# A change to a kernel

A Trainium2 kernel in raw Bass for eight cores. Each change is traced through the code before it is run; then its result is given, and at the end why.

## The inputs

From the reference program:

~~~python
D_MODEL = 1024
BATCH = 1
SEQ = 2048
DEPTH = 2
DEC_BATCH = 8
DEC_SEQ = 8
PAST_LEN = 8192
PAGE_SIZE = 128
SB_HEADS = 8
SB_HEAD_DIM = 64
SB_WIDTH = SB_HEADS * SB_HEAD_DIM
SB_BLOCK = 128
SB_BIAS_INIT = -6.0
GDN_HEADS = 4
GDN_DK = 128
GDN_DV = 128
GDN_QK_WIDTH = GDN_HEADS * GDN_DK
GDN_V_WIDTH = GDN_HEADS * GDN_DV
GDN_QKV_WIDTH = 2 * GDN_QK_WIDTH + GDN_V_WIDTH
GDN_CONV = 4
GDN_CHUNK = 64
SC_WIDTH = D_MODEL
SC_CONV = 3
AB_IN_COLS = 4 * SB_WIDTH + GDN_QKV_WIDTH + GDN_V_WIDTH + 2 * GDN_HEADS
AB_MIX_WIDTH = SB_WIDTH + GDN_V_WIDTH
L_AB = (DEPTH + 1) // 2
L_C = DEPTH // 2
NORM_EPS = 1e-6
kernel_name = "stickbreak_gdn_shortconv_hybrid_step"
_drawn_inputs = setup_inputs
def setup_inputs(seed: int = 0) -> dict:
    key = jax.random.key(seed)
    ks = jax.random.split(key, 24)
    f32 = jnp.float32
    n_pages = PAST_LEN // PAGE_SIZE
    n_used = DEC_BATCH * n_pages
    n_pool = n_used + max(1, n_used // 4)
    page_table = jax.random.permutation(ks[0], n_pool)[:n_used].reshape(DEC_BATCH, n_pages).astype(jnp.int32)
    dt = jnp.exp(jax.random.uniform(ks[1], (L_AB, GDN_HEADS), f32, np.log(1e-3), np.log(1e-1)))
    return {
        "x_prompt": jax.random.normal(ks[2], (BATCH, SEQ, D_MODEL), f32),
        "x_sample": jax.random.normal(ks[3], (DEC_BATCH, DEC_SEQ, D_MODEL), f32),
        "cache_sb_k": jax.random.normal(ks[4], (L_AB, n_pool, PAGE_SIZE, SB_HEADS, SB_HEAD_DIM), f32),
        "cache_sb_v": jax.random.normal(ks[5], (L_AB, n_pool, PAGE_SIZE, SB_HEADS, SB_HEAD_DIM), f32),
        "state_gdn": jax.random.normal(ks[6], (L_AB, DEC_BATCH, GDN_HEADS, GDN_DK, GDN_DV), f32) * GDN_DK ** -0.5,
        "state_gdn_conv": jax.random.normal(ks[7], (L_AB, DEC_BATCH, GDN_CONV - 1, GDN_QKV_WIDTH), f32),
        "state_sconv": jax.random.normal(ks[8], (L_C, DEC_BATCH, SC_CONV - 1, SC_WIDTH), f32),
        "page_table": page_table,
        "norm_w": 1.0 + 0.02 * jax.random.normal(ks[9], (DEPTH, D_MODEL), f32),
        "ab_w_in": jax.random.normal(ks[10], (L_AB, D_MODEL, AB_IN_COLS), f32) * D_MODEL ** -0.5,
        "ab_sb_bias": SB_BIAS_INIT + 0.5 * jax.random.normal(ks[19], (L_AB, SB_HEADS), f32),
        "ab_conv_w": jax.random.normal(ks[11], (L_AB, GDN_CONV, GDN_QKV_WIDTH), f32) * GDN_CONV ** -0.5,
        "ab_a_log": jnp.log(jax.random.uniform(ks[12], (L_AB, GDN_HEADS), f32, 1.0, 16.0)),
        "ab_dt_bias": dt + jnp.log(-jnp.expm1(-dt)),
        "ab_out_norm_w": 1.0 + 0.02 * jax.random.normal(ks[13], (L_AB, GDN_DV), f32),
        "ab_w_out": jax.random.normal(ks[14], (L_AB, AB_MIX_WIDTH, D_MODEL), f32) * AB_MIX_WIDTH ** -0.5,
        "sc_w_in": jax.random.normal(ks[15], (L_C, D_MODEL, 4 * SC_WIDTH), f32) * D_MODEL ** -0.5,
        "sc_conv_w": jax.random.normal(ks[16], (L_C, SC_CONV, SC_WIDTH), f32) * SC_CONV ** -0.5,
        "sc_w_out": jax.random.normal(ks[17], (L_C, SC_WIDTH, D_MODEL), f32) * SC_WIDTH ** -0.5,
        "final_norm_w": 1.0 + 0.02 * jax.random.normal(ks[18], (D_MODEL,), f32),
    }
def setup_inputs(seed=0):
    import zlib
    import numpy as np
    out = dict(_drawn_inputs(seed))
    spreads = {}
    factors = {'ab_sb_bias': 36.608,
     'ab_out_norm_w': 5.01,
     'final_norm_w': 8.407,
     'cache_sb_k': 8.0,
     'cache_sb_v': 8.0}
    for name, (base, spread) in spreads.items():
        noise = np.random.default_rng([zlib.crc32(name.encode()), seed]).standard_normal(out[name].shape)
        drawn = base * np.exp(spread * noise) if base else spread * noise
        out[name] = jnp.asarray(drawn.astype(out[name].dtype))
    for name, factor in factors.items():
        out[name] = (out[name] * factor).astype(out[name].dtype)
    return out
~~~

## The kernel

This version passes the check below. Parts that the changes do not touch are left out, as marked.

~~~python
from contextlib import ExitStack
import numpy as np
import concourse.bass as bass
from concourse import mybir
F32 = mybir.dt.float32
F32R = mybir.dt.float32r
I32 = mybir.dt.int32
ACT = mybir.ActivationFunctionType
ALU = mybir.AluOpType
P = 128
D = 1024
KC = D // P
NCORE = 8
SEQ = 2048
OWN = SEQ // NCORE
TS = 8
HALO = 8
T = SEQ + TS
WIN0 = SEQ - OWN - HALO
WQ = OWN + HALO
WIN = WQ + TS
EPS = 1e-6
SBH, SBD = 8, 64
SBW = SBH * SBD
GH = 4
PAGE = 128
NPAGE = 64
BA = 2 * GH
VB = SBW + BA
GDN_TAPS, SC_TAPS = 4, 3
GW = 412
# ... lines 32 to 34 left out
class Stage:
    def __init__(self, nc, name):
        self.nc, self.name, self.ctx, self.sems = nc, name, ExitStack(), []
# ... lines 38 to 43 left out
    def sb(self, name, shape, dt=F32):
        return self.ctx.enter_context(self.nc.sbuf_tensor(f"{self.name}_{name}", shape, dt))
    def psum(self, name, shape):
        return self.ctx.enter_context(self.nc.psum_tensor(f"{self.name}_{name}", shape, F32))
    def sem(self, name):
        self.sems.append(self.nc.alloc_semaphore(f"{self.name}_{name}"))
        return self.sems[-1]
    def block(self):
# ... lines 52 to 54 left out
def rows_and_split(nc, name, src, w_dram, w_rows_dram, xh, xl, rstd, raw, dst, stored, next_w):
    NX, NB, NRAW = 2, 4, 4
# ... lines 57 to 60 left out
    W = widths[-1]
# ... lines 62 to 65 left out
    with Stage(nc, name) as st:
        x = st.sb("x", [P, NX, KC, W])
        sq = st.sb("sq", [P, KC, W])
        total = st.sb("total", [P, 2, W])
# ... lines 70 to 76 stand in the diff
        acc = st.psum("acc", [P, NB, 512])
        w_in, const_set = st.sem("w_in"), st.sem("const_set")
        x_in = [st.sem(f"x_in{b}") for b in range(NX)]
        raw_in = [st.sem(f"raw_in{b}") for b in range(NRAW)]
        w_rounded, reduced = st.sem("w_rounded"), st.sem("reduced")
        w_split = [st.sem(f"w_split_{s}") for s in ("dve", "pool")]
        squared, row_summed, row_logs, row_set = (st.sem(s) for s in ("squared", "row_summed", "row_logs", "row_set"))
        summed, logged, factor_set = st.sem("summed"), st.sem("logged"), st.sem("factor_set")
        rounded, split_off = st.sem("rounded"), st.sem("split_off")
# ... lines 86 to 92 stand in the diff
                if n >= NX:
                    sp.wait_ge(split_off, (n - NX + 1) * KC)
                    sp.wait_ge(squared, n - NX + 1)
                sp.dma_start(x[:, n % NX, :, 0:widths[n]], by_chunk(src)[:, :, groups[n]]).then_inc(x_in[n % NX], 16)
            def load_weights(c):
                if c >= NRAW:
                    sp.wait_ge(*is_split(c - NRAW))
                sp.dma_start(raws[c % NRAW], w_rows_dram[:, c]).then_inc(raw_in[c % NRAW], 16)
# ... lines 101 to 122 left out
        def subtract_weights(eng, c):
            eng.wait_ge(w_rounded, c + 1)
            eng.tensor_tensor(lo[:, c], raws[c % NRAW], hi[:, c].bitcast(F32), ALU.subtract).then_inc(w_split[c % 2], 1)
        @block.gpsimd
        def _(pool):
            def reduce(n):
                pool.wait_ge(squared, n + 1)
                if n >= 2:
                    pool.wait_ge(summed, n - 1)
                for half in (4, 2):
                    pool.tensor_tensor(sq[:, 0:half, 0:widths[n]], sq[:, 0:half, 0:widths[n]],
                                       sq[:, half:2 * half, 0:widths[n]], ALU.add)
                    pool.drain()
                pool.tensor_tensor(total[:, n % 2, 0:widths[n]], sq[:, 0, 0:widths[n]], sq[:, 1, 0:widths[n]], ALU.add
                                   ).then_inc(reduced, 1)
            subtract_weights(pool, 1)
            subtract_weights(pool, 3)
            reduce(0)
            subtract_weights(pool, 5)
            subtract_weights(pool, 7)
            for n in range(1, NG):
                reduce(n)
# ... lines 145 to 150 left out
        def _(act):
# ... lines 152 to 171 left out
            def row(b):
# ... lines 173 to 202 left out
        def _(pe):
            pe.wait_ge(const_set, 2)
            def sums(n):
                pe.wait_ge(reduced, n + 1)
                b = batch_of[n]
                at = groups[n].start - groups[batches[b][0]].start
# ... lines 209 to 238 left out
        def _(dve):
            dve.memset(eps[:], EPS).then_inc(const_set, 1)
            dve.memset(mean[:], 1.0 / D).then_inc(const_set, 1)
            def subtract_x(n):
                for c in range(KC):
                    dve.wait_ge(rounded, n * KC + c + 1)
                    dve.scalar_tensor_tensor(xl[:, c, groups[n]], x[:, n % NX, c, 0:widths[n]], w[:, c:c + 1],
                                             xh[:, c, groups[n]].bitcast(F32), ALU.mult, ALU.subtract).then_inc(split_off, 1)
            dve.wait_ge(w_in, 16)
            subtract_x(0)
            subtract_weights(dve, 0)
            subtract_weights(dve, 2)
            subtract_x(1)
            subtract_weights(dve, 4)
            subtract_weights(dve, 6)
            for j in range(NJ):
                if j + 2 < NG:
                    subtract_x(j + 2)
                o, i = out_ready(dve, j, 1)
                dve.wait_ge(factor_set, j + 1)
                dve.tensor_scalar(o, i, factor[:, j:j + 1], None, ALU.mult).then_inc(dve_out, 1)
                if j == NG - 4:
                    next_w.subtract(dve, 0)
# ... lines 262 to 267 left out
        mm = pe.matmul(out, w_lo(c), x_hi(c), start=False, stop=(n == KC - 1))
    return mm
class Weights:
    def __init__(self, nc, w_dram, raw, hi, lo, loaded, rounded, ready):
        self.nc, self.w_dram, self.raw, self.hi, self.lo = nc, w_dram, raw, hi, lo
        self.loaded, self.rounded, self.ready, self.used = loaded, rounded, ready, None
        self.raws, self.splits = len(raw), len(hi)
    @classmethod
    def of_stage(cls, st, w_dram, raws, splits, used):
        raw = st.sb("w_raw", [P, raws, KC, P])
        hi, lo = (st.sb(s, [P, splits, KC, P], F32R) for s in ("w_hi", "w_lo"))
        tiles = lambda t: [t[:, n] for n in range(t.shape[1])]
        w = cls(st.nc, w_dram, tiles(raw), tiles(hi), tiles(lo), [st.sem(f"w_loaded{b}") for b in range(raws)],
# ... lines 281 to 285 left out
    def load(self, sp, n):
        if n >= self.raws:
            sp.wait_ge(self.ready, n - self.raws + 1)
        sp.dma_start(self.raw[n % self.raws], self.w_dram[n]).then_inc(self.loaded[n % self.raws], 16)
    def round(self, eng, n):
        eng.wait_ge(self.loaded[n % self.raws], n // self.raws * 16 + 16)
# ... lines 292 to 294 left out
        copy(self.hi[n % self.splits], self.raw[n % self.raws]).then_inc(self.rounded, 1)
    def subtract(self, eng, n):
        eng.wait_ge(self.rounded, n + 1)
        eng.tensor_tensor(self.lo[n % self.splits], self.raw[n % self.raws],
                          self.hi[n % self.splits].bitcast(F32), ALU.subtract).then_inc(self.ready, 1)
    def product(self, pe, out, n, xh, xl, cols, x_split=None, order=range(KC)):
# ... lines 301 to 303 left out
def convolve(dve, parts, w, taps):
    for i in range(taps):
        for y, x in parts:
            v = x[:, i:i + y.shape[-1]]
            if i == 0:
                ins = dve.tensor_scalar(y, v, w[:, 0:1], None, ALU.mult)
            else:
                ins = dve.scalar_tensor_tensor(y, v, w[:, i:i + 1], y, ALU.mult, ALU.add)
        if i < taps - 1:
# ... lines 313 to 319 stand in the diff
    wide = lambda n: len(blocks[n][1]) > 1
    kind = lambda n: blocks[n][2]
# ... lines 322 to 324 left out
    nth = lambda of, n: of.index(n) + 1
# ... lines 326 to 332 left out
    def sums_behind(n, m):
        if n - 2 not in normed:
            return []
        count, last = len(blocks[n - 2][1]), len(blocks[n][1]) - 1
        return [g for g in range(count) if min(g + 1, last) == m]
    with Stage(nc, name) as st:
# ... lines 339 to 341 left out
            w.add_split(*(st.sb(f"{s}{n}", [P, KC, P], F32R)[:] for s in ("w_hi", "w_lo")))
# ... lines 343 to 349 stand in the diff
        acc = st.psum("acc", [P, NB, 512])
        ss = st.psum("ss", [P, 2, 512])
        const_set, par_in = st.sem("const_set"), st.sem("par_in")
# ... lines 353 to 359 stand in the diff
        def buffer(n):
            at = same(n).index(n)
            b, of = (y_wide, wide_stored) if wide(n) else (y_short, short_stored)
            return b[:, at % len(of), 0:width[n]], of[at % len(of)], at // len(of) * 16
        @block.sync
        def _(sp):
            def store(n):
# ... lines 367 to 372 stand in the diff
                if n + AHEAD < NBLK:
                    w.load(sp, n + AHEAD)
                if 1 <= n <= NBLK:
                    if kind(n - 1) == "plain":
                        sp.wait_ge(copied, first_item[n])
                        store(n - 1)
                    elif kind(n - 1) != "qk":
                        sp.wait_ge(activated, nth(silu, n - 1))
                        store(n - 1)
                if n - 3 in normed:
                    sp.wait_ge(scaled, sums_before[n - 3] + len(blocks[n - 3][1]))
                    store(n - 3)
            sp.wait_ge(tail_out, len(conv))
            sp.dma_start(tail_dram, tail[:]).then_inc(tail_stored, 16)
            sp.wait_ge(tail_stored, 16)
            for n in range(NBLK):
# ... lines 389 to 394 stand in the diff
            def sum_of(n, m):
                k, g = sums_before[n] + m, parts(n)[m]
# ... lines 397 to 403 stand in the diff
                for k in range(first_item[n], first_item[n + 1]):
                    if k >= NB:
                        pe.wait_ge(copied, k - NB + 1)
                    g = items[k][1]
                    w.product(pe, acc[:, k % NB, 0:g.stop - g.start], n, xh, xl, g).then_inc(product, 1)
                    for m in sums_behind(n, k - first_item[n]):
                        sum_of(n - 2, m)
        @block.scalar
        def _(act):
            act.wait_ge(const_set, 2)
# ... lines 414 to 435 stand in the diff
                if n - 2 in normed:
                    roots(n - 2)
                if n + AHEAD < NBLK:
                    w.round(act, n + AHEAD)
                if n in silu:
                    y, _, _ = buffer(n)
                    if n in conv:
                        act.wait_ge(convolved, nth(conv, n))
                    else:
                        act.wait_ge(copied, first_item[n + 1])
                    nc.scalar.activation(y, y, ACT.Silu).then_inc(activated, 1)
                if n in normed:
                    act.wait_ge(activated, nth(silu, n))
                    for m in range(min(2, len(parts(n)))):
                        square(n, m)
        @block.vector
        def _(dve):
            dve.memset(ones[:], 1.0).then_inc(const_set, 1)
            dve.memset(eps[:], EPS).then_inc(const_set, 1)
# ... lines 455 to 462 left out
            def copy(n, k, to):
                g = items[k][1]
                at = g.start - cols[n].start
                dve.wait_ge(product, k + 1)
                dve.tensor_tensor(to[:, at:at + g.stop - g.start], acc[:, k % NB, 0:g.stop - g.start], rstd[:, g], ALU.mult
                                  ).then_inc(copied, 1)
            def scale_behind(n, m):
                for at in sums_behind(n, m):
# ... lines 471 to 477 stand in the diff
                y, _, _ = buffer(n)
# ... lines 479 to 485 left out
                else:
                    i = blocks[n][4]
                    prompt, taps = width[n] - TS, par[:, i, H:]
                    early = parts(n)[-1].start
# ... lines 490 to 494 left out
                    if early:
                        dve.drain()
                        convolve(dve, [(y[:, 0:early], x[:, 0:H + early])], taps, GDN_TAPS)
                    copy(n, ks[-1], x[:, H:])
                    dve.drain()
                    dve.tensor_copy(xs[:, H:], x[:, H + prompt:H + prompt + TS])
                    dve.drain()
                    dve.tensor_copy(tail[:, i, 0:H], x[:, prompt:prompt + H])
                    dve.tensor_copy(tail[:, i, H:], xs[:, TS:]).then_inc(tail_out, 1)
                    convolve(dve, [(y[:, early:prompt], x[:, early:H + prompt]), (y[:, prompt:prompt + TS], xs)],
                             taps, GDN_TAPS).then_inc(convolved, 1)
                    dve.drain()
                    scale_behind(n, len(ks) - 1)
                    if n + AHEAD < NBLK:
                        w.subtract(dve, n + AHEAD)
def constants():
# ... lines 511 to 531 stand in the diff
    NB = NFULL + 1
    PART = 4
    N = NPAIR * NB
    STEPS = [(i, b) for g in range(0, NPAIR, 2) for b in reversed(range(NB)) for i in (g, g + 1)]
    with Stage(nc, name) as st:
        q_raw, q = (st.sb(s, [P, NPAIR, WQ]) for s in ("q_raw", "q"))
# ... lines 538 to 555 stand in the diff
        totals, plus, carried, weights = (st.sem(s) for s in ("totals", "plus", "carried", "weights"))
        used, gated, stored = st.sem("used"), st.sem("gated"), st.sem("stored")
        block = st.block()
        FIRST = NFULL - PART
        SPLIT = 113
        def where(s):
            i, b = STEPS[s]
            at = b * KB - WIN0
# ... lines 564 to 566 left out
        def load_keys(eng, i, late):
            rows = slice(i * P, (i + 1) * P)
            if late:
                eng.dma_start(k[:, i, NFULL, 1:REST + 1], k_dram[rows, NFULL * KB:SEQ - 1]).then_inc(k_in[i][0], 16)
            blocks = slice(FIRST, NFULL) if late else slice(0, FIRST)
            eng.dma_start(k[:, i, blocks, 1:], k_dram[rows, blocks.start * KB:blocks.stop * KB].rearrange("d (b k) -> d b k", k=KB)
                          ).then_inc(k_in[i][int(not late)], 16)
        def load_values(eng, i, late):
            cols = slice(i * P, (i + 1) * P)
            rows = lambda b, n: bass.AP(vb_dram.tensor, (b * KB - 1) * VB + cols.start, [[VB, P], [KB * VB, n], [1, P]])
            if late:
                eng.dma_start(v[0:REST + 1, i, NFULL], vb_dram[NFULL * KB - 1:SEQ - 1, cols]).then_inc(v_in[i][0], 16)
                eng.dma_start(v[:, i, FIRST:NFULL], rows(FIRST, PART)).then_inc(v_in[i][0], 16)
                return
            eng.dma_start(v[:, i, 1:FIRST], rows(1, FIRST - 1)).then_inc(v_in[i][1], 16)
            for at, to in ((1, SPLIT), (SPLIT, P)):
                eng.dma_start(v[at:to, i, 0], vb_dram[at - 1:to - 1, cols]).then_inc(v_in[i][1], 16)
        @block.sync
# ... lines 585 to 597 stand in the diff
                sync.dma_start(gate[:, i], win_dram[(Z0 + i) * P:(Z0 + i + 1) * P, 0:WQ]).then_inc(gate_in[i], 16)
            for late in (True, False):
                for i in range(2, NPAIR):
                    load_keys(sync, i, late)
                    load_values(sync, i, late)
# ... lines 603 to 608 stand in the diff
            pool.memset(k[:, :, :, 0:1], 0.0)
            pool.memset(total[:], 0.0)
            pool.drain()
            pool.sem_inc(zeros_set, 1)
            for g in range(0, NPAIR, 2):
                for n in range(2):
                    for i in (g, g + 1):
                        pool.wait_ge(v_in[i][n], (32, 48)[n])
# ... lines 617 to 625 stand in the diff
                pe.wait_ge(q_scaled, i + 1)
                if b == NFULL:
# ... lines 628 to 631 left out
                    pe.wait_ge(weights, s - 2)
                    pe.wait_ge(totals, totals_by(s))
# ... lines 634 to 645 stand in the diff
                    if d > c:
                        mm = pe.matmul(z[0:rows, s % 3, h, c:d], ident[0:rows, 0:rows], masked[0:rows, m:m + d - c],
                                       start=False, stop=True, skip_group_check=True)
                mm.then_inc(carried, 1)
            def apply(s):
                i, b, rows, c, _, _ = where(s)
# ... lines 652 to 670 left out
        def _(act):
            act.dma_start(q_raw[:, 1], win_dram[(Q0 + 1) * P:(Q0 + 2) * P, 0:WQ]).then_inc(q_in[1], 16)
            load_keys(act, 1, True)
            load_values(act, 1, True)
            nc.scalar.preload_act_table_set("natural_log_exp_and_others")
            def weigh(s):
                _, _, rows, c, _, _ = where(s)
                act.wait_ge(carried, s + 1)
                if s >= 3:
                    act.wait_ge(used, s - 2)
                nc.scalar.activation(a[0:rows, s % 3, :, c:], z[0:rows, s % 3, :, c:WQ], ACT.Exp).then_inc(weights, 1)
            for s in range(N + 1):
                if s < N:
                    _, _, rows, c, _, _ = where(s)
                    t_s = t[0:rows, s % 2, :, c:]
                    act.wait_ge(scores, s + 1)
                    if s >= 2:
                        act.wait_ge(plus, s - 1)
                    nc.scalar.activation(t_s, z[0:rows, s % 3, :, c:WQ], ACT.Exp).then_inc(exps, 1)
                    act.wait_ge(exps, s + 1)
                    nc.scalar.activation(t_s, t_s, ACT.Ln, bias=1.0).then_inc(logs, 1)
                if s >= 1:
# ... lines 693 to 720 stand in the diff
            def gate_pair(i):
                dve.wait_ge(used, N // 2 * (i // 2) + 2 * NB - 1 + i % 2)
                dve.wait_ge(gate_in[i], 16)
                dve.tensor_tensor(o[:, i], out[:, i % 2, 0:WQ], gate[:, i], ALU.mult).then_inc(gated, 1)
            scale(0)
            scale(1)
            dve.wait_ge(zeros_set, 1)
            for s in range(N):
                i, b, rows, c, d, m = where(s)
# ... lines 730 to 740 left out
                sp_s = sp[0:rows, s % 3, :, c:]
                dve.wait_ge(logs, s + 1)
                if s >= 3:
# ... lines 744 to 749 stand in the diff
                                      .to_broadcast([rows, 2, d - c]), ALU.mult)
                    dve.drain()
# ... lines 752 to 757 left out
def head_constants():
    r = np.arange(2 * SBH * TS)[:, None]
    half, head, query = r // 32 % 2, r % 32 // TS, r % TS
# ... lines 761 to 763 left out
    return np.repeat(np.arange(P, dtype=np.int32)[:, None], NPAGE, 1)
BLK = 32
PER = P // BLK
HALF = P // 2
def gdn_and_pages(nc, name, kv_dram, q_dram, vb_dram, win_dram, rate_dram, out_w_dram, consts, same_block_dram, state_dram,
# ... lines 769 to 773 left out
    ALL = NCH + 1
    FIRST_OUT = WIN0 // P
    GROUP = P // (H * PER)
    NGROUP = NCH // GROUP
# ... lines 778 to 782 left out
    before = lambda j, n=1: ORDER[ORDER.index(j) - n] if ORDER.index(j) >= n else None
    out_before = lambda j: outs[outs.index(j) - 1] if outs.index(j) else None
    NP = 4
    NX = NPAGE // NP
# ... lines 787 to 790 left out
    W = NP * HQ
    HALF_Q, VH = HQ // 2, SBW // 2
# ... lines 793 to 836 left out
    blocks, solved, solved_t = (nc.dram_tensor(f"{name}_{s}", (NGROUP * P, BLK * BLK), F32, kind="Internal").ap()
# ... lines 838 to 840 left out
    def block_rows(m, j, d):
        rows = m[j * H * PER:(j + 1) * H * PER].rearrange("(h d) (i c) -> d i h c", d=PER, c=BLK)
# ... lines 843 to 846 left out
    with Stage(nc, name) as st:
# ... lines 848 to 854 left out
        beta, g, tmp, log_beta, minus_gc, gc, gcb, k_scale, to_last, eg_last = (st.sb(s, [P, ALL, H]) for s in (
            "beta", "g", "tmp", "log_beta", "minus_gc", "gc", "gcb", "k_scale", "to_last", "eg_last"))
        ss, rstd = (st.sb(s, [P, H]) for s in ("ss", "rstd"))
        ones, eps = st.sb("ones", [P, P]), st.sb("eps", [P, 1])
        ident_r = st.sb("ident_r", [P, P], F32R)
        from_here, later = (next_w.hi[0][:, n * KC // 2:(n + 1) * KC // 2] for n in range(2))
# ... lines 861 to 870 left out
        ev, vb, kd = mat("ev"), mat("vb"), mat("kd")
# ... lines 872 to 874 left out
        pages, row = (st.sb(s, [P, NPAGE], I32) for s in ("pages", "row"))
        index = pages
# ... lines 877 to 881 left out
        bias = st.sb("bias", [1, SBH])
        bias_rows = st.sb("bias_rows", [P, 1])
# ... lines 884 to 896 left out
        const_in, ba_in, state_in, const_set = (st.sem(s) for s in ("const_in", "ba_in", "state_in", "const_set"))
        zeros_set, zeros_y_set, cleared = st.sem("zeros_set"), st.sem("zeros_y_set"), st.sem("cleared")
# ... lines 899 to 909 left out
        table_in, proj_in, bias_in, late_in = (st.sem(s) for s in ("table_in", "proj_in", "bias_in", "late_in"))
# ... lines 911 to 915 left out
        absolute, shrunk, logs = st.sem("absolute"), st.sem("shrunk"), st.sem("logs")
        plus, summed, carried, weights, used = (st.sem(s) for s in ("plus", "summed", "carried", "weights", "used"))
        masked_out, head_picked, page_done = st.sem("masked_out"), st.sem("head_picked"), st.sem("page_done")
        block = st.block()
# ... lines 920 to 1037 left out
        def _(pool):
            def gather(x):
                if x >= NX:
                    return
                b = x % NBUF
                if x >= NBUF:
                    pool.wait_ge(used, x - NBUF + 1)
                for p in range(NP):
                    at = index[:, x * NP + p:x * NP + p + 1]
                    pool.indirect_dma_start(kvp[b][:, p], None, pool_dram, bass.IndirectOffsetOnAxis(ap=at, axis=0)
                                            ).then_inc(page_in[b], 16)
            pool.memset(kv[:, 4], 0.0).then_inc(zeros_set, 1)
            pool.wait_ge(indexed, 1)
            gather(0)
            for s in (y_s[:], y2[:], yt32[:], y[:], yt64[:], r32[:]):
                pool.memset(s, 0.0)
            pool.drain()
            pool.memset(r64[:], 0.0).then_inc(zeros_y_set, 1)
            for x in range(1, NBUF):
                gather(x)
            for step, j in STEPS:
                if step == "page_apply":
                    gather(j + NBUF)
# ... lines 1061 to 1399 left out
            dve.tensor_copy(ident_r[:], consts["ident"][:])
            dve.tensor_copy(from_here, four(consts["from_here"][:]))
            dve.tensor_copy(later, four(consts["later"][:]))
# ... lines 1403 to 1425 left out
                dve.tensor_scalar(s[:, NCH], s[:, NCH], consts["upto"][:, TS - 1:TS], None, ALU.mult)
# ... lines 1427 to 1446 left out
            dve.tensor_copy(mask_new[:].rearrange("k (n q) -> k n q", q=TS), each_head(consts["not_earlier"][0:TS, 0:TS]))
# ... lines 1448 to 1573 left out
def finish(nc, name, mix_dram, gate, w, x_dram, par_dram, norm1_dram, norm2_dram, y_dram, tail_dram,
# ... lines 1575 to 1577 left out
    NB = 6
    OUT0, SC, OUT1, NW = 0, KC, 5 * KC, 6 * KC
    AHEAD = 2
    with Stage(nc, name) as st:
# ... lines 1582 to 1586 left out
        mix = st.sb("mix", [P, KC - GH, WIN])
        h0, h1, h2, xn, sq = (full(s) for s in ("h0", "h1", "h2", "xn", "sq"))
        mix_hi, mix_lo, xn_hi, xn_lo, y_hi, y_lo = (full(s, F32R) for s in (
            "mix_hi", "mix_lo", "xn_hi", "xn_lo", "y_hi", "y_lo"))
        rstd = st.sb("rstd", [P, 2, WIN])
# ... lines 1592 to 1599 left out
        ss = st.psum("ss", [P, 2, 512])
        const_set, params_in, mix_in, h0_in = (st.sem(s) for s in ("const_set", "params_in", "mix_in", "h0_in"))
        mix_rounded, mix_split = st.sem("mix_rounded"), st.sem("mix_split")
        added, squared, summed, rstd_log, rstd_set = (st.sem(s) for s in (
            "added", "squared", "summed", "rstd_log", "rstd_set"))
        scaled, xn_rounded, xn_split = st.sem("scaled"), st.sem("xn_rounded"), st.sem("xn_split")
        u_out, gb_out, gz_out, cu_out = (st.sem(s) for s in ("u_out", "gb_out", "gz_out", "cu_out"))
        gated, y_rounded, y_split, tail_out = (st.sem(s) for s in ("gated", "y_rounded", "y_split", "tail_out"))
        block = st.block()
# ... lines 1609 to 1619 left out
        def _(sp):
            sp.dma_start(mix[:], by_chunk(mix_dram[0:SBW])).then_inc(mix_in, 16)
            sp.dma_start(h0[:], by_chunk(x_dram)).then_inc(h0_in, 16)
            sp.dma_start(par[:], par_dram).then_inc(params_in, 16)
            sp.dma_start(norm_w[:, 0], norm1_dram).then_inc(params_in, 16)
            sp.dma_start(norm_w[:, 1], norm2_dram).then_inc(params_in, 16)
            for n in range(w.raws, NW):
                w.load(sp, n)
            sp.wait_ge(tail_out, KC)
            sp.dma_start(tail_dram, tail[:]).then_inc(stored, 16)
            for c in range(KC):
                sp.wait_ge(scaled, KC + c + 1)
                sp.dma_start(y_dram[c * P:(c + 1) * P], xn[:, c]).then_inc(stored, 16)
            sp.wait_ge(stored, 16 * (1 + KC))
            sp.wait_ge(states_stored, 32)
        @block.tensor
        def _(pe):
            pe.wait_ge(const_set, 1)
            def multiply(n, hi, lo, split=None):
                pe.wait_ge(w.ready, n + 1)
                if n >= NB:
                    pe.wait_ge(*bank_free(n - NB))
                w.product(pe, banked(n), n, hi, lo, slice(0, WIN), split, MIX_ORDER if n < SC else range(KC)).then_inc(product, 1)
            def sums(i, c):
                pe.wait_ge(squared, i * KC + c + 1)
                pe.matmul(ss[:, i, 0:WIN], mean[:], sq[:, c], start=(c == 0), stop=(c == KC - 1)).then_inc(summed, 1)
            for i, (first, hi, lo, split) in enumerate(((OUT0, mix_hi, mix_lo, mix_split), (OUT1, y_hi, y_lo, y_split))):
                for c in range(KC):
                    multiply(first + c, hi, lo, split if c == 0 else None)
                    if c >= 2:
                        sums(i, c - 2)
                sums(i, KC - 2)
                sums(i, KC - 1)
                if i == 0:
                    for n in range(SC, OUT1):
                        multiply(n, xn_hi, xn_lo, xn_split if n == SC else None)
        @block.scalar
        def _(act):
# ... lines 1658 to 1667 left out
            def root(i):
# ... lines 1669 to 1705 left out
        def _(dve):
# ... lines 1707 to 1721 left out
            def add(i, c):
# ... lines 1723 to 1726 left out
            def scale(i):
# ... lines 1728 to 1740 left out
            for j in range(KC):
# ... lines 1742 to 1747 left out
                dve.tensor_tensor(x[:, H:], banked(n + 2), u[:, b], ALU.mult).then_inc(cu_out, 1)
# ... lines 1749 to 1752 left out
                dve.drain()
                dve.tensor_copy(tail[:, j, 0:H], x[:, WQ:WQ + H])
                dve.tensor_copy(tail[:, j, H:], xs[:, TS:]).then_inc(tail_out, 1)
# ... lines 1756 to 1758 left out
                dve.drain()
# ... lines 1760 to 1762 left out
                dve.drain()
                dve.wait_ge(gz_out, j + 1)
                dve.tensor_tensor(y_j, y_j, gz[:, b], ALU.mult).then_inc(gated, 1)
# ... lines 1766 to 1768 left out
            for c in range(KC):
                add(1, c)
            scale(1)
def hybrid_step(nc, i, o, tmp):
    vb_stored = [nc.alloc_semaphore(f"vb_stored{b}") for b in range(2)]
    pw_loaded = [nc.alloc_semaphore(f"pw_loaded{b}") for b in range(2)]
    pw_rounded, pw_ready = nc.alloc_semaphore("pw_rounded"), nc.alloc_semaphore("pw_ready")
# ... lines 1776 to 1782 stand in the diff
        raw_tiles = [raw[:, n * KC * P:(n + 1) * KC * P].rearrange("p (c n) -> p c n", c=KC) for n in range(2)]
        hi, lo = (sb(s, [P, KC, P], F32R)[:] for s in ("pw_hi0", "pw_lo0"))
        plain = lambda n: (i["w_proj"][n], CTX, "plain", o["k"][n * P:(n + 1) * P])
        window = lambda n: (i["w_proj"][SBW // P + n], OWN_WINDOW, "gate" if n >= Z0 else "plain", tmp["win"][n * P:(n + 1) * P])
        def delta(part, h):
            n = 3 * h + part
            _, groups, factor = GDN_PLAN[n]
            dst = tmp["gdn_kv"][(2 * h + part - 1) * P:(2 * h + part) * P] if part else tmp["gdn_q"][h * P:(h + 1) * P]
            return i["w_gdn"][n], groups, "v" if part == 2 else "qk", dst, n, factor
        blocks = []
        for h in range(GH):
            between = (window(Q0 + 2 * h), window(Q0 + 2 * h + 1)) if h < 2 else (window(GZ0 + 2 * h - 4), window(GZ0 + 2 * h - 3))
            blocks += [delta(1, h), between[0], plain(h), between[1], delta(2, h), delta(0, h)]
# ... lines 1796 to 1805 stand in the diff
            bufs = [sb(f"buf{n}", [P, 4 * KC * P]) for n in range(3)]
# ... lines 1807 to 1809 left out
            gdn_and_pages(nc, "gdn", tmp["gdn_kv"], tmp["gdn_q"], o["vb"], tmp["win"], i["rate"], i["out_norm_w"], consts,
                          i["join_halves"], i["state"], o["k"], i["sb_bias"], i["sb_bias_rows"], i["pages"], i["page_rows"],
# ... lines 1812 to 1814 left out
    nc.clear_and_free_semaphores([*vb_stored, *pw_loaded, pw_rounded, pw_ready, tail_stored, states_stored, y_stored, *w_loaded, w_rounded, w_ready])
# ... lines 1816 to 1824 left out
def kernel(x_prompt, x_sample, cache_sb_k, cache_sb_v, state_gdn, state_gdn_conv, state_sconv, page_table,
# ... lines 1826 to 1869 left out
    dram = lambda n, s, dt, kind: nc.dram_tensor(n, s, dt, kind=kind).ap()
    i = {n: dram(f"in_{n}", v.shape, mybir.dt.from_np(v.dtype), "ExternalInput") for n, v in maps[0].items()}
    o = {n: dram(f"out_{n}", s, F32, "ExternalOutput") for n, s in outs.items()}
    tmp = {n: dram(f"tmp_{n}", s, F32, "Internal") for n, s in temps.items()}
# ... lines 1874 to 1876 left out
    def rows(of, heads):
# ... lines 1878 to 1889 left out
    sp, ss = tails("tail_sc", list(range(KC)))
    return (y_p, y_s, k_p, v_p, k_s, v_s, c(results[-1]["new_state"][0])[None, None],
            np.stack([r["new_state"][1] for r in results])[None], gp, gs, sp, ss)
~~~

## The check

Each version is built for the chip and then run in the instruction-level simulator with its race detector on. The run must end, and the outputs must be finite and agree with the reference within bounds. A version can fail by a data race, a semaphore race, a deadlock, NaN or inf, wrong values, a read of memory that it has not written, or a refusal by the build. The simulator fills memory that was never written with NaN and refuses most reads of bytes that still belong to an earlier tile.

## Change 1, to the kernel above

~~~diff
--- before.py
+++ after.py
@@ -70,7 +70,6 @@
         w = st.sb("w", [P, KC])
         mean, eps = st.sb("mean", [P, P]), st.sb("eps", [P, 1])
         factor = st.sb("factor", [P, NJ])
-        raw_more = st.sb("raw_more", [P, VB])
         hi, lo = (st.sb(s, [P, KC, VB], F32R) for s in ("hi", "lo"))
         out = st.sb("out", [P, 2, VB])
         ss, st_ = st.psum("ss", [P, 2, 512]), st.psum("st", [P, 2, 512])
@@ -86,7 +85,7 @@
         product, act_out, dve_out = st.sem("product"), st.sem("act_out"), st.sem("dve_out")
         block = st.block()
         is_split = lambda c: (w_split[c % 2], c // 2 + 1)
-        raws = [raw[:, n * VB:(n + 1) * VB] for n in range(NRAW - 1)] + [raw_more[:]]
+        raws = [raw[:, n * VB:(n + 1) * VB] for n in range(NRAW - 1)] + [out[:, 1]]
         @block.sync
         def _(sp):
             def load_x(n):
@@ -313,7 +312,7 @@
             dve.drain()
     return ins
 GDN_PLAN = [x for h in range(GH) for x in ((h, OWN_WINDOW, P ** -0.5), (GH + h, CTX, 1.0), (2 * GH + h, CTX, None))]
-def project(nc, name, blocks, par_dram, xh, xl, rstd, w, tail_dram, tail_stored):
+def project(nc, name, blocks, par_dram, xh, xl, rstd, w, bias_dram, bias_key, ones_r, tail_dram, tail_stored):
     H = GDN_TAPS - 1
     NPAR = H + GDN_TAPS
     NBLK, NB, NS, AHEAD = len(blocks), 6, 4, 3
@@ -343,7 +342,11 @@
         x = st.sb("x", [P, H + T])
         xs = st.sb("xs", [P, H + TS])
         y_wide, y_short = st.sb("y_wide", [P, 2, T]), st.sb("y_short", [P, NS, WIN])
-        sq, root = st.sb("sq", [P, 2, GW]), st.sb("root", [P, 2, GW])
+        sq = st.sb("sq", [P, 3, GW])
+        root = sq
+        bias, bias_lo, bias_pair = (st.sb(s, [P, SBH]) for s in ("bias", "bias_lo", "bias_pair"))
+        bias_hi = st.sb("bias_hi", [P, SBH], F32R)
+        first_row = st.sb("first_row", [P, 2])
         par = st.sb("par", [P, len(conv), NPAR])
         tail = st.sb("tail", [P, len(conv), 2 * H])
         ones, eps = st.sb("ones", [P, P]), st.sb("eps", [P, 1])
@@ -353,7 +356,7 @@
         convolved, activated = st.sem("convolved"), st.sem("activated")
         squared, summed, logs = st.sem("squared"), st.sem("summed"), st.sem("logs")
         root_set, scaled = st.sem("root_set"), st.sem("scaled")
-        tail_out = st.sem("tail_out")
+        tail_out, bias_in = st.sem("tail_out"), st.sem("bias_in")
         wide_stored = [st.sem(f"wide_stored{b}") for b in range(2)]
         short_stored = [st.sem(f"short_stored{b}") for b in range(NS)]
         block = st.block()
@@ -367,6 +370,8 @@
                 y, stored, _ = buffer(n)
                 sp.dma_start(blocks[n][3], y).then_inc(stored, 16)
             sp.dma_start(par[:], par_dram).then_inc(par_in, 16)
+            for row in (0, 1, SBD, SBD + 1):
+                sp.dma_start(bias[row:row + 1], bias_dram).then_inc(bias_in, 16)
             for n in range(2, AHEAD):
                 w.load(sp, n)
             for n in range(NBLK + 4):
@@ -389,6 +394,34 @@
                 if n not in [m for m in range(NBLK) for l in same(m) if l > m and buffer(l)[1] is buffer(m)[1]]:
                     _, stored, before = buffer(n)
                     sp.wait_ge(stored, before + 16)
+        @block.gpsimd
+        def _(pool):
+            pool.memset(bias_key[:].bitcast(F32), 0.0)
+            pool.memset(ones_r[:].bitcast(F32), 1.0)
+            pool.memset(first_row[:], 0.0)
+            pool.drain()
+            for at in (0, SBD):
+                pool.memset(first_row[at:at + 1, 0:1], 1.0)
+            pool.drain()
+            pool.tensor_scalar(first_row[:, 1:2], first_row[:, 0:1], -1.0, 1.0, ALU.mult, ALU.add)
+            pool.drain()
+            pool.wait_ge(const_set, 2)
+            pool.wait_ge(bias_in, 64)
+            for at in (0, SBD):
+                r = slice(at, at + 2)
+                pool.tensor_copy(bias_hi[r], bias[r])
+                pool.drain()
+                pool.tensor_tensor(bias_lo[r], bias[r], bias_hi[r].bitcast(F32), ALU.subtract)
+                pool.drain()
+                pool.tensor_scalar(bias_lo[r], bias_lo[r], first_row[r, 1:2], None, ALU.mult)
+                pool.tensor_scalar(bias_pair[r], bias_hi[r].bitcast(F32), first_row[r, 0:1], None, ALU.mult)
+                pool.drain()
+                pool.tensor_tensor(bias_pair[r], bias_pair[r], bias_lo[r], ALU.add)
+                pool.drain()
+                for i in range(SBH // 2):
+                    h = 2 * i + at // SBD
+                    pool.tensor_scalar(bias_key[r, i, 1:], ones[r, 0:P - 1], bias_pair[r, h:h + 1], None, ALU.mult)
+            pool.drain()
         @block.tensor
         def _(pe):
             pe.wait_ge(const_set, 2)
@@ -397,7 +430,7 @@
                 pe.wait_ge(squared, k + 1)
                 if k >= 2:
                     pe.wait_ge(logs, k - 1)
-                pe.matmul(ss[:, k % 2, 0:g.stop - g.start], ones[:], sq[:, k % 2, 0:g.stop - g.start],
+                pe.matmul(ss[:, k % 2, 0:g.stop - g.start], ones[:], sq[:, k % 3, 0:g.stop - g.start],
                           start=True, stop=True).then_inc(summed, 1)
             for n in range(NBLK):
                 pe.wait_ge(w.ready, n + 1)
@@ -414,22 +447,20 @@
             def square(n, m):
                 k, g = sums_before[n] + m, parts(n)[m]
                 y, _, _ = buffer(n)
-                if k >= 2:
-                    act.wait_ge(summed, k - 1)
-                nc.scalar.activation(sq[:, k % 2, 0:g.stop - g.start], y[:, g], ACT.Square).then_inc(squared, 1)
+                if k >= 3:
+                    act.wait_ge(scaled, k - 2)
+                nc.scalar.activation(sq[:, k % 3, 0:g.stop - g.start], y[:, g], ACT.Square).then_inc(squared, 1)
             def roots(n):
                 nc.scalar.preload_act_table_set("natural_log_exp_and_others")
                 for m, g in enumerate(parts(n)):
                     k = sums_before[n] + m
-                    r = root[:, k % 2, 0:g.stop - g.start]
+                    r = root[:, k % 3, 0:g.stop - g.start]
                     act.wait_ge(summed, k + 1)
-                    if k >= 2:
-                        act.wait_ge(scaled, k - 1)
                     nc.scalar.activation(r, ss[:, k % 2, 0:g.stop - g.start], ACT.Ln, bias=eps[:, 0:1]).then_inc(logs, 1)
+                    act.wait_ge(logs, k + 1)
+                    nc.scalar.activation(r, r, ACT.Exp, scale=-0.5).then_inc(root_set, 1)
                     if m + 2 < len(parts(n)):
                         square(n, m + 2)
-                    act.wait_ge(logs, k + 1)
-                    nc.scalar.activation(r, r, ACT.Exp, scale=-0.5).then_inc(root_set, 1)
             for n in range(1, AHEAD):
                 w.round(act, n)
             for n in range(NBLK):
@@ -471,7 +502,7 @@
                     y, _, _ = buffer(n - 2)
                     k, g = sums_before[n - 2] + at, parts(n - 2)[at]
                     dve.wait_ge(root_set, k + 1)
-                    dve.scalar_tensor_tensor(y[:, g], y[:, g], blocks[n - 2][5], root[:, k % 2, 0:g.stop - g.start],
+                    dve.scalar_tensor_tensor(y[:, g], y[:, g], blocks[n - 2][5], root[:, k % 3, 0:g.stop - g.start],
                                              ALU.mult, ALU.mult).then_inc(scaled, 1)
             for n in range(NBLK):
                 ks = range(first_item[n], first_item[n + 1])
@@ -511,21 +542,21 @@
     k, q = np.arange(P)[:, None], np.arange(P)[None, :]
     mats = dict(
         ident=k == q,
-        suffix=-1.0 * (k >= q),
         suffix0=-1.0 * ((k >= q) | (k == 0)),
         earlier=k < q,
         not_earlier=-1e30 * (k >= q),
+        suffix=-1.0 * (k >= q),
         upto=k <= q,
         later=-1e30 * (k > q),
         from_here=1e30 * (q >= k),
     )
     assert list(mats) == CONST
     return np.stack([m.astype(np.float32) for m in mats.values()], 1)
-CONST = ["ident", "suffix", "suffix0", "earlier", "not_earlier", "upto", "later", "from_here"]
+CONST = ["ident", "suffix0", "earlier", "not_earlier", "suffix", "upto", "later", "from_here"]
 def join_halves():
     k, c = np.arange(P)[:, None], np.arange(P // 2)[None, :]
     return -1.0 * (k // 32 == 1 - c // 32).astype(np.float32)
-def prompt_attention(nc, name, k_dram, vb_dram, win_dram, bias_dram, consts, held, const_dram, mix):
+def prompt_attention(nc, name, k_dram, vb_dram, win_dram, bias_key, ones_r, consts, held, const_dram, mix):
     NPAIR, KB = SBH // 2, P - 1
     NFULL = (SEQ - 1) // KB
     REST = SEQ - 1 - NFULL * KB
@@ -538,18 +569,14 @@
         k = st.sb("k", [P, NPAIR, NB, P])
         v = st.sb("v", [P, NPAIR, NB, P])
         gate, o = (st.sb(s, [P, NPAIR, WQ]) for s in ("gate", "o"))
-        bias, bias_lo, bias_pair = (st.sb(s, [P, SBH]) for s in ("bias", "bias_lo", "bias_pair"))
-        bias_hi = st.sb("bias_hi", [P, SBH], F32R)
-        bias_rows = st.sb("bias_rows", [P, NPAIR, WQ], F32R)
-        ones = st.sb("ones", [P, WQ])
-        is_key = st.sb("is_key", [P, P], F32R)
         ident, suffix, earlier, masked = (consts[s] for s in ("ident", "suffix0", "earlier", "not_earlier"))
         total = st.sb("total", [1, 2, 2, WQ])
         t, sp, a = (st.sb(s, [P, n, 2, WQ]) for s, n in (("t", 2), ("sp", 3), ("a", 3)))
         z = st.psum("z", [P, 3, 2, 512])
         out = st.psum("out", [P, 2, 512])
-        consts_in = st.sem("consts_in")
-        bias_in, const_set, zeros_set = st.sem("bias_in"), st.sem("const_set"), st.sem("zeros_set")
+        consts_in, later_consts_in = st.sem("consts_in"), st.sem("later_consts_in")
+        NFIRST = CONST.index("suffix")
+        zeros_set = st.sem("zeros_set")
         q_in, gate_in = ([st.sem(f"{s}{i}") for i in range(NPAIR)] for s in ("q_in", "gate_in"))
         k_in, v_in, v_set = ([[st.sem(f"{s}{i}{n}") for n in range(2)] for i in range(NPAIR)] for s in ("k_in", "v_in", "v_set"))
         q_scaled, scores, exps, logs = (st.sem(s) for s in ("q_scaled", "scores", "exps", "logs"))
@@ -585,13 +612,12 @@
         def _(sync):
             sync.dma_start(q_raw[:, 0], win_dram[Q0 * P:(Q0 + 1) * P, 0:WQ]).then_inc(q_in[0], 16)
             load_keys(sync, 0, True)
-            sync.dma_start(held[:], const_dram).then_inc(consts_in, 16)
-            for row in (0, 1, SBD, SBD + 1):
-                sync.dma_start(bias[row:row + 1], bias_dram).then_inc(bias_in, 16)
+            sync.dma_start(held[:, 0:NFIRST], const_dram[:, 0:NFIRST]).then_inc(consts_in, 16)
             load_values(sync, 0, True)
             for i in range(2):
                 load_keys(sync, i, False)
                 load_values(sync, i, False)
+            sync.dma_start(held[:, NFIRST:], const_dram[:, NFIRST:]).then_inc(later_consts_in, 16)
             for i in range(NPAIR):
                 if i >= 2:
                     sync.dma_start(q_raw[:, i], win_dram[(Q0 + i) * P:(Q0 + i + 1) * P, 0:WQ]).then_inc(q_in[i], 16)
@@ -603,6 +629,7 @@
             for i in range(NPAIR):
                 sync.wait_ge(gated, i + 1)
                 sync.dma_start(mix[i * P:(i + 1) * P, 0:WQ], o[:, i]).then_inc(stored, 16)
+            sync.wait_ge(later_consts_in, 16)
             sync.wait_ge(stored, 16 * NPAIR)
         @block.gpsimd
         def _(pool):
@@ -617,9 +644,7 @@
                         pool.memset(v[0:1, i, (FIRST, 0)[n]:(NB, FIRST)[n]], 0.0).then_inc(v_set[i][n], 1)
         @block.tensor
         def _(pe):
-            pe.wait_ge(const_set, 1)
             pe.wait_ge(zeros_set, 1)
-            pe.wait_ge(consts_in, 16)
             head = [slice(h * SBD, (h + 1) * SBD) for h in range(2)]
             def score(s):
                 i, b, rows, c, _, _ = where(s)
@@ -634,12 +659,13 @@
                 for h in range(2):
                     pe.matmul(z[0:rows, s % 3, h, c:WQ], k[head[h], i, b, 0:rows], q[head[h], i, c:], start=True, stop=False)
                 for h in range(2):
-                    mm = pe.matmul(z[0:rows, s % 3, h, c:WQ], is_key[head[h], 0:rows], bias_rows[head[h], i, c:],
+                    mm = pe.matmul(z[0:rows, s % 3, h, c:WQ], bias_key[head[h], i, 0:rows], ones_r[head[h], c:],
                                    start=False, stop=True)
                 mm.then_inc(scores, 1)
             def carry(s):
                 _, _, rows, c, d, m = where(s)
                 pe.wait_ge(plus, s + 1)
+                pe.wait_ge(consts_in, 16)
                 for h in range(2):
                     mm = pe.matmul(z[0:rows, s % 3, h, c:WQ], suffix[0:rows, 0:rows], sp[0:rows, s % 3, h, c:], start=False,
                                    stop=True, skip_group_check=True)
@@ -693,28 +719,6 @@
                     weigh(s - 1)
         @block.vector
         def _(dve):
-            dve.memset(bias_rows[:].bitcast(F32), 0.0)
-            dve.memset(is_key[:].bitcast(F32), 0.0)
-            dve.memset(ones[:], 1.0)
-            dve.drain()
-            dve.wait_ge(bias_in, 64)
-            dve.wait_ge(consts_in, 16)
-            for at in (0, SBD):
-                r = slice(at, at + 2)
-                dve.tensor_copy(bias_hi[r], bias[r])
-                dve.tensor_copy(is_key[r, 1:], ones[r, 0:KB])
-                dve.drain()
-                dve.tensor_tensor(bias_lo[r], bias[r], bias_hi[r].bitcast(F32), ALU.subtract)
-                dve.drain()
-                dve.tensor_scalar(bias_lo[r], bias_lo[r], ident[r, at + 1:at + 2], None, ALU.mult)
-                dve.drain()
-                dve.scalar_tensor_tensor(bias_pair[r], bias_hi[r].bitcast(F32), ident[r, at:at + 1], bias_lo[r], ALU.mult, ALU.add)
-                dve.drain()
-                for i in range(NPAIR):
-                    h = 2 * i + at // SBD
-                    dve.tensor_scalar(bias_rows[r, i], ones[r], bias_pair[r, h:h + 1], None, ALU.mult)
-            dve.drain()
-            dve.sem_inc(const_set, 1)
             def scale(i):
                 dve.wait_ge(q_in[i], 16)
                 dve.tensor_scalar(q[:, i], q_raw[:, i], SBD ** -0.5, None, ALU.mult).then_inc(q_scaled, 1)
@@ -744,6 +748,8 @@
                     dve.wait_ge(carried, s - 2)
                 dve.scalar_tensor_tensor(sp_s, t[0:rows, s % 2, :, c:], 25.0, z[0:rows, s % 3, :, c:WQ], ALU.min, ALU.max)
                 dve.drain()
+                if s == 0:
+                    dve.wait_ge(consts_in, 16)
                 if d > c:
                     dve.tensor_tensor(sp[0:rows, s % 3, :, c:d], sp[0:rows, s % 3, :, c:d],
                                       earlier[0:rows, m:m + d - c].rearrange("p (h c) -> p h c", h=1)
@@ -1776,7 +1782,9 @@
     tail_stored, states_stored, y_stored = (nc.alloc_semaphore(f"{s}_stored") for s in ("tail", "states", "y"))
     w_loaded = [nc.alloc_semaphore(f"w_loaded{b}") for b in range(6)]
     w_rounded, w_ready = nc.alloc_semaphore("w_rounded"), nc.alloc_semaphore("w_ready")
-    with ExitStack() as early:
+    with ExitStack() as bias_held, ExitStack() as early:
+        bias_key = bias_held.enter_context(nc.sbuf_tensor("bias_key", [P, SBH // 2, P], F32R))
+        ones_r = bias_held.enter_context(nc.sbuf_tensor("ones_r", [P, WQ], F32R))
         sb = lambda name, shape, dt=F32: early.enter_context(nc.sbuf_tensor(name, shape, dt))
         xh, xl, rstd = sb("xh", [P, KC, T], F32R), sb("xl", [P, KC, T], F32R), sb("rstd", [P, T])
         raw = sb("raw", [P, 2 * KC * P])
@@ -1796,10 +1804,11 @@
         blocks += [window(Z0 + n) for n in range(SBW // P)]
         w = Weights(nc, [b[0] for b in blocks], raw_tiles, [hi], [lo], pw_loaded, pw_rounded, pw_ready)
         rows_and_split(nc, "rows", i["x"], i["norm_w0"], i["w_rows"], xh, xl, rstd, raw, o["vb"], vb_stored, w)
-        project(nc, "proj", blocks, i["par_gdn"], xh, xl, rstd, w, o["tail_gdn"], tail_stored)
-    with nc.sbuf_tensor("consts", [P, len(CONST), P], F32) as held:
+        project(nc, "proj", blocks, i["par_gdn"], xh, xl, rstd, w, i["sb_bias"], bias_key, ones_r, o["tail_gdn"], tail_stored)
+        early.close()
+        held = bias_held.enter_context(nc.sbuf_tensor("consts", [P, len(CONST), P], F32))
         consts = {s: held[:, n] for n, s in enumerate(CONST)}
-        prompt_attention(nc, "pattn", o["k"], o["vb"], tmp["win"], i["sb_bias"], consts, held, i["const"], tmp["mix"])
+        prompt_attention(nc, "pattn", o["k"], o["vb"], tmp["win"], bias_key, ones_r, consts, held, i["const"], tmp["mix"])
         with ExitStack() as late:
             sb = lambda name, shape, dt=F32: late.enter_context(nc.sbuf_tensor(name, shape, dt))
             gate, state = sb("gate", [P, GH, WIN]), sb("state", [P, 2, GH, P])
~~~

### Trace

1. Hunks in order.
   - `rows_and_split`: `raw_more` goes; raw slot 3 becomes `out[:, 1]`.
   - `project` signature: bias and key arguments. Buffers: `sq` has 3 slots, `root = sq`; new `bias*`, `first_row`, semaphore `bias_in`.
   - Sync: four bias row DMAs. A new Pool block writes `bias_key` and `ones_r`.
   - PE, ACT and DVE: `k % 3` indices. `square` waits on `scaled`; `roots` loses its `scaled` wait and its second `square` moves behind Exp.
   - `constants`/`CONST`: `suffix` moves to index 4.
   - `prompt_attention`: bias buffers and `const_set` go, the constants arrive in two DMAs, and the bias matmul operands change.
   - `hybrid_step`: `bias_held` holds `bias_key`, `ones_r` and `consts`.

2. Raw slot 3. VB = 520, so `raws[3]` is a [P, 520] view, like the old one. It holds c = 3 and c = 7; load 7 waits `is_split(3)`, Pool's second increment. Could an output write hit it before `subtract_weights(pool, 7)` has read it? An output contracts over all eight chunks and so needs lo(7), and evacuation follows the product. The waits inside PE and `out_ready` are left out, but lo[:, 7] had to be awaited before a finished product already. Output bytes in `out` therefore come after that read. The rounding read of slot 3 precedes `w_rounded`, which the subtraction waits on.

3. `sq` rotation. A wide block has 2056 / 412, five parts; an own-window block (272) has one. Block 0 is items 0..4, block 5 is item 5, block 6 is items 6..10. This takes the left-out widths to follow GW.
   - Items 0, 1: squared into slots 0, 1 with no wait. In `roots(0)`, item 0: `summed >= 1` shows that PE has read slot 0; Ln overwrites it, `logs >= 1`, Exp, then item 2 into the unused slot 2.
   - Item 3 into slot 0: `scaled >= 1`, so DVE has read root 0. Item 4 into slot 1: `scaled >= 2`.
   - Item 5 goes into slot 2 after `scaled >= 3`; items 6 and 7 into slots 0 and 1 after 4 and 5. Item 5's root at n = 7 is still in slot 2. Item 8 then waits `scaled >= 6`, which is item 5.
   - The last, item 23 into slot 2, waits `scaled >= 21`.
   Every overwrite follows its slot's last reader.

4. Can the later waits close a cycle? In block 2 DVE copies item 0, copies 1, and scales 0 once `root_set >= 1`. PE issues sum 0 after product 1, sum 1 after product 2. ACT does root 0, square 2, root 1, then square 3 needs `scaled >= 1`. That needs only root 0 and copy 1, both free of square 3. Sum 2 needs square 2, already issued. The same shift holds for square 4. At n = 6, square 7 needs `scaled >= 5`, finished by DVE in block 2. At n = 8, square 8 needs item 5's scaling in DVE block 7, whose root ACT made at n = 7. PE may run ahead within six banks. No cycle.

5. `ss` still has two banks. Sum k waits `logs >= k - 1`, so Ln of k - 2 has read that bank. Dropping the old `scaled` wait before Ln matters only for the root slot, and `square` now guards the slot earlier. Squaring part m + 2 after Exp reads other columns of `y` than the scaling of parts up to m.

6. Pool setup. `first_row` is cleared, drained, set at partitions 0 and 64, drained; column 1 becomes 1 - column 0, drained. `const_set >= 2` covers both DVE memsets, so `ones` exists. `bias_in >= 64` is the full total of four DMAs, so a partial count cannot pass. For at = 0: hi, drain, lo = bias - hi, drain, then row 0 of lo becomes 0 and row 1 of hi becomes 0 in `bias_pair`; drain, add. Row 0 holds hi and row 1 holds lo; rows 64 and 65 are alike. Each dependent pair has a drain between, and all operands are SBUF. The starts 0 and 64 agree inside each instruction. The Trainium skill does not say how Pool rounds to float32r; the output dtype is F32R just as on DVE before.

7. Algebra. Old: is_key (1 for keys 1..127) times bias rows. New: `bias_key[r, i, 1:]` = bias_pair for h = 2i + at/64, against `ones_r` = 1. Column 0 stays at the memset zero, and so do the other 62 rows per head. The result is hi + lo for every real key and 0 for key 0, as before. `ones_r` is fully written before its multiplication; the F32-view memset is the method used for `is_key` and 1.0 is exact. Shapes: [64, rows] and [64, WQ - c], matching z.

8. Removed waits in `prompt_attention`. `const_set` guarded the bias operands, now written in the previous stage and closed by `pool.drain()` before that block ends; the stage exit is left out, though k and win already rely on it. `consts_in` guarded constants: NFIRST = 4 covers ident, suffix0, earlier and not_earlier. PE reads suffix and ident in `carry`, behind its new wait; DVE reads `earlier` after the s == 0 wait; `score` reads none. `apply` is left out. The other four planes go under `later_consts_in`, awaited by sync before the block ends. The dict order and `CONST` agree, and later stages index by name.

9. Space, against about 212,800 B. Early: 65,792 × 2 + 8,224 + 8,192 + 8,192 = 156,192; with 2,048 + 1,056 it is 159,296. Rows adds 33,280 + 4,160 + about 670 + 104·W. W is not printed; the old total allows W up to about 160, the new one about 150. Sixteen groups over 2056 with the last largest give W = 136, 14,144 B, and about 211,550 in all: it fits by about 1.3 KB.

10. `project`: 159,296 + y 20,800 + x and xs about 8,320 + sq 4,944 + small ones about 1,350 = about 194,700. Two added split pairs (8,192 each) give about 211,100, under the limit; a third pair would not have fitted before either. Their count is left out.

11. Lifetimes. `early.close()` frees xh and the rest before `consts` is taken, and the second close is empty. `bias_key` and `ones_r` stay live through `gdn_and_pages` and `finish`, 3,104 B more in each. The gdn total cannot be formed; its reuse of `next_w.hi[0]` hints at little slack, so a refusal there stays open. `finish` has eleven 8,704 B tensors, 95,744 B, beside buffers of 49,152 B, and is less exposed by the printed sizes.

12. Weighing. No printed line shows a fault. The riskiest new access is Ln and the next square writing slots of the shared `sq`/`root`; `act.wait_ge(summed, k + 1)` and `act.wait_ge(scaled, k - 2)` close it. The remaining risk is a space refusal from the long-lived bias tensors or the rows width. The forecast is a pass.

Verdict before the run: it passes the check (chance of passing: 80 in 100).

### Result

The version passed the check. It also gave the right result on a Trainium2 chip.

## Why change 1 passed

A near version deadlocked:

~~~text
DeadlockException: Deadlock detected!
simulate(): machine quiescent with 11 timeline(s) still parked — deadlock:
  Core 0: DVE waits for ACT, ACT waits for DVE.
  Core 0: DVE is stuck at I-4692 (TensorScalarPtr, kernel.py:505): proj_root_set (Sem126) is 5 and must be >= 6. ACT I-4309 (Activation, kernel.py:461) would add 1, but comes 3 instructions after I-4304, where ACT is stuck; 18 more instructions would add to it.
  Core 0: ACT is stuck at I-4304 (Activation, kernel.py:452): proj_scaled (Sem127) is 5 and must be >= 6. DVE I-4692 (TensorScalarPtr, kernel.py:505) would add 1, but DVE is stuck at it; 18 more instructions would add to it.
[cut]
~~~

From that version to this one:

~~~diff
--- before.py
+++ after.py
@@ -343,5 +343,5 @@
         xs = st.sb("xs", [P, H + TS])
         y_wide, y_short = st.sb("y_wide", [P, 2, T]), st.sb("y_short", [P, NS, WIN])
-        sq = st.sb("sq", [P, 2, GW])
+        sq = st.sb("sq", [P, 3, GW])
         root = sq
         bias, bias_lo, bias_pair = (st.sb(s, [P, SBH]) for s in ("bias", "bias_lo", "bias_pair"))
@@ -431,5 +431,5 @@
                 if k >= 2:
                     pe.wait_ge(logs, k - 1)
-                pe.matmul(ss[:, k % 2, 0:g.stop - g.start], ones[:], sq[:, k % 2, 0:g.stop - g.start],
+                pe.matmul(ss[:, k % 2, 0:g.stop - g.start], ones[:], sq[:, k % 3, 0:g.stop - g.start],
                           start=True, stop=True).then_inc(summed, 1)
             for n in range(NBLK):
@@ -448,12 +448,12 @@
                 k, g = sums_before[n] + m, parts(n)[m]
                 y, _, _ = buffer(n)
-                if k >= 2:
-                    act.wait_ge(scaled, k - 1)
-                nc.scalar.activation(sq[:, k % 2, 0:g.stop - g.start], y[:, g], ACT.Square).then_inc(squared, 1)
+                if k >= 3:
+                    act.wait_ge(scaled, k - 2)
+                nc.scalar.activation(sq[:, k % 3, 0:g.stop - g.start], y[:, g], ACT.Square).then_inc(squared, 1)
             def roots(n):
                 nc.scalar.preload_act_table_set("natural_log_exp_and_others")
                 for m, g in enumerate(parts(n)):
                     k = sums_before[n] + m
-                    r = root[:, k % 2, 0:g.stop - g.start]
+                    r = root[:, k % 3, 0:g.stop - g.start]
                     act.wait_ge(summed, k + 1)
                     nc.scalar.activation(r, ss[:, k % 2, 0:g.stop - g.start], ACT.Ln, bias=eps[:, 0:1]).then_inc(logs, 1)
@@ -503,5 +503,5 @@
                     k, g = sums_before[n - 2] + at, parts(n - 2)[at]
                     dve.wait_ge(root_set, k + 1)
-                    dve.scalar_tensor_tensor(y[:, g], y[:, g], blocks[n - 2][5], root[:, k % 2, 0:g.stop - g.start],
+                    dve.scalar_tensor_tensor(y[:, g], y[:, g], blocks[n - 2][5], root[:, k % 3, 0:g.stop - g.start],
                                              ALU.mult, ALU.mult).then_inc(scaled, 1)
             for n in range(NBLK):
~~~

The change could most easily have broken in `square`, because `root = sq` makes one slot serve an item from its squaring until DVE has scaled with it. Three items can be outstanding: block 5's only item, 5, and block 6's first two, 6 and 7. ACT squares 6 and 7 at n = 6 but makes item 5's root only at n = 7, in `roots(5)`.

With three slots, `act.wait_ge(scaled, k - 2)` asks for 5 at item 7. Item 4 supplies that count, scaled during block 2. Item 8 asks for 6, after item 5's root at n = 7 and its scaling in DVE block 7.

The near version had `sq` with two slots and `act.wait_ge(scaled, k - 1)`. Item 7 then asked for 6, which is item 5's scaling. The message shows this: `proj_scaled` is 5 and must be >= 6 on ACT, while DVE needs `proj_root_set` >= 6, which ACT would add 3 instructions after the one where it is stuck. The message gives the counts; that they belong to items 7 and 5 follows from the code.

The deciding rule comes from the code: ACT must not wait for a scaling whose root it issues later in its own program.

The trace in hindsight. The forecast was right. Steps 3 and 4 decided it: "At n = 6, square 7 needs `scaled >= 5`, finished by DVE in block 2" is the count that separates this version from the near one, where it was 6. The message's 5 done plus one plus "18 more" confirms the trace's 24 items. Step 9 rested on a guessed W = 136, step 10 on an unprinted count of added pairs, and steps 2 and 8 on left-out waits, on `apply` and on the stage exit. The pass settles the space doubts of steps 9 to 11.

To carry over. When a change merges two rotating buffers into one, count the items that are live from first write to last read across the short blocks, and check that each reuse wait asks only for work whose producer the waiting engine has already issued.
